# One hybrid transformer layer with dilated attention, retention and gated feed-forward

A Trainium2 kernel in Tile, and a series of changes to it. Each change is traced through the code, then its result is given.

The kernel runs in phases: adaptive normalisation and input projection, retention, dilated attention, the sample rows' mixing, the output projection and the feed-forward, with DRAM tiles such as `d_r`, `d_qk` and `d_v` carrying data between them. Operands of the large matmuls are split into a float32r high part and a remainder, and TensorE accumulates the products in PSUM. In `phase_in`, twelve jobs of eight steps each load and split weight pieces, run `gemm`, and let `evac` turn the result into stores, while `pend` holds split query and key tiles until `qk_T` transposes them. A store queued by `later` is issued by the second `tick` after it, which for a store queued within a step is the `tick` of the following step. Tile gives out the pool slots and orders accesses to a tile by the order of the code.

## The inputs

The reference program's inputs, by name, type and shape:

~~~text
x_prompt: float32 [1, 2048, 1024]
x_sample: float32 [8, 4, 1024]
cache_attn_k: float32 [1, 8, 2048, 8, 64]
cache_attn_v: float32 [1, 8, 2048, 8, 64]
state_ret: float32 [1, 8, 4, 64, 128]
c_prompt: float32 [1, 1024]
c_sample: float32 [8, 1024]
w_ada: float32 [1, 1024, 6144]
b_ada: float32 [1, 6144]
norm1_g: float32 [1, 1024]
w_in: float32 [1, 1024, 3072]
w_out: float32 [1, 1024, 1024]
norm2_g: float32 [1, 1024]
w_gate: float32 [1, 1024, 2816]
w_up: float32 [1, 1024, 2816]
w_down: float32 [1, 2816, 1024]
final_g: float32 [1024]
~~~

## The kernel

This version passes the check below. Parts that the changes do not touch are left out, as marked.

~~~python
from contextlib import ExitStack
import concourse.bass as bass
import concourse.tile as tile
from concourse import mybir
from concourse._compat import with_exitstack
F32 = mybir.dt.float32
F32R = mybir.dt.float32r
AF = mybir.ActivationFunctionType
ALU = mybir.AluOpType
PSUM = bass.MemoryType.PSUM
DRAM = bass.MemoryType.DRAM
T, DM, NS, NB, NT4 = 2048, 1024, 32, 8, 4
HD, NAH, NRH, RV = 64, 8, 4, 128
DFF, NFF = 2816, 22
EPS = 1e-6
NEG = -1.0e30
HT = 1024
VW = 132
LOG_G = [__import__("math").log1p(-(2.0 ** (-5.0 - h))) for h in range(NRH)]
def _gpow(h, n):
    import math
    return float(math.exp(n * LOG_G[h]))
def _constants():
# ... lines 24 to 41 left out
    rfreq = np.power(10000.0, -lin.astype(np.float64)).astype(f)
    def rot(pos):
        out = np.zeros((len(pos), 2, 3, 2, 32), f)
        for i, fr in enumerate((rfreq, afreq)):
# ... lines 46 to 93 left out
def hybrid_step(ctx: ExitStack, tc: tile.TileContext, i: dict, o: dict):
    nc = tc.nc
    pe, act, dve, pool, sp = nc.tensor, nc.scalar, nc.vector, nc.gpsimd, nc.sync
    def f32(ap):
        return ap.bitcast(F32)
    def rr(ap):
        return ap.bitcast(F32R)
    def dma(dst, src):
        sp.dma_start(f32(dst) if dst.dtype == F32R else dst, f32(src) if src.dtype == F32R else src)
    stores = [[], []]
    def later(dst, src):
        stores[1].append((dst, src))
    def tick():
        for a in stores[0]:
            dma(*a)
        stores[0], stores[1] = stores[1], []
    def settle():
        tick()
        tick()
    uid = [0]
    def phase():
        s = ExitStack()
        def pools(name, bufs, space=None):
            uid[0] += 1
            kw = {} if space is None else {"space": space}
            return s.enter_context(tc.tile_pool(name=f"{name}{uid[0]}", bufs=bufs, **kw))
        return s, pools
    const = ctx.enter_context(tc.tile_pool(name="const", bufs=1))
    dram = ctx.enter_context(tc.tile_pool(name="dram", bufs=1, space=DRAM))
    d_g = dram.tile([9, 2, DM], F32, name="d_g")
    d_qk = [[dram.tile([512, T], F32R, name=f"d_qk{a}{b}") for b in range(2)] for a in range(2)]
    d_v = dram.tile([T, NAH, VW], F32R, name="d_v")
    d_r = dram.tile([T, 1536], F32, name="d_r")
    d_mix = [dram.tile([1024, T], F32R, name=f"d_mix{a}") for a in range(2)]
    d_x1 = dram.tile([T, DM], F32, name="d_x1")
    d_h2 = [dram.tile([DM, T + NS], F32R, name=f"d_h2{a}") for a in range(2)]
    d_mx = [dram.tile([3, T], F32, name=f"d_mx{h}") for h in range(NAH)]
    d_den = [dram.tile([2, T], F32, name=f"d_den{h}") for h in range(NAH)]
    d_x1s = dram.tile([NS, DM], F32, name="d_x1s")
    d_zs = dram.tile([NS, 3072], F32, name="d_zs")
    ident = const.tile([128, 128], F32, name="ident")
    identr = const.tile([128, 128], F32R, name="identr")
    nhalf = const.tile([128, 4], F32, name="nhalf")
    zero = const.tile([128, 64], F32, name="zero")
    modA = [const.tile([128, 8, 9], F32, name=f"modA{n}") for n in range(2)]
    modB = [const.tile([128, 8, 9], F32, name=f"modB{n}") for n in range(2)]
    ng = [const.tile([128, 8], F32, name=f"ng{n}") for n in range(2)]
    csT = const.tile([128, 8, 9], F32, name="csT")
    mixs = const.tile([128, 8, 64], F32R, name="mixs")
    def rstd_of(dst, ssum, n, tmp):
        dve.tensor_scalar(tmp, ssum, 1.0 / n, EPS, ALU.mult, ALU.add)
        w = dst.shape[-1]
        pool.tensor_tensor(dst, tmp, nhalf[0:dst.shape[0], 0:w], ALU.pow)
    def rotate(dst, src, tab, kind, tmp_pool, np_, name):
        t1 = tmp_pool.tile([np_, 512], F32, tag="rt1", name="rt1")
        t2 = tmp_pool.tile([np_, 512], F32, tag="rt2", name="rt2")
        if kind == 0:
            cos, sin, nsin = (tab[:, 0, j].rearrange("p v (o d) -> p v o d", o=1) for j in range(3))
            v = lambda a: a.rearrange("p (v g d) -> p v g d", v=2, d=32)
            hv = lambda a, k: a.rearrange("p (v g k d) -> p v g k d", v=2, k=2, d=32)[:, :, :, k, :]
            dve.tensor_tensor(v(t1), v(src), cos.to_broadcast([np_, 2, 8, 32]), ALU.mult)
            dve.tensor_tensor(hv(t2, 0), hv(src, 1), nsin.to_broadcast([np_, 2, 4, 32]), ALU.mult)
            dve.tensor_tensor(hv(t2, 1), hv(src, 0), sin.to_broadcast([np_, 2, 4, 32]), ALU.mult)
        else:
            s = 1 if kind == 1 else 0
            cos, sin, nsin = (tab[:, 0, j, s].rearrange("p (o d) -> p o d", o=1) for j in range(3))
            v = lambda a: a.rearrange("p (g d) -> p g d", d=32)
            hv = lambda a, k: a.rearrange("p (g k d) -> p g k d", k=2, d=32)[:, :, k, :]
            dve.tensor_tensor(v(t1), v(src), cos.to_broadcast([np_, 16, 32]), ALU.mult)
            dve.tensor_tensor(hv(t2, 0), hv(src, 1), nsin.to_broadcast([np_, 8, 32]), ALU.mult)
            dve.tensor_tensor(hv(t2, 1), hv(src, 0), sin.to_broadcast([np_, 8, 32]), ALU.mult)
        pool.tensor_tensor(dst, t1, t2, ALU.add)
# ... lines 166 to 173 left out
    def phase_in():
        st, P = phase()
        with st:
# ... lines 177 to 184 left out
            xnp = P("xnp", 2)
            rotp = P("rotp", 3)
            zp = P("zp", 3)
            zhp = P("zhp", 2)
            stg = P("stg", 2)
            psz = P("psz", 4, PSUM)
            pst = P("pst", 4, PSUM)
            rots = one.tile([NS, 2, 3, 2, 32], F32, name="rots")
            cin = xp.tile([128, DM], F32, tag="x", name="cin")[0:9]
            hsT = one.tile([128, 8, 64], F32R, name="hsT")
            mods = one.tile([9, 512], F32, name="mods")
            bada = xnp.tile([128, 2, 512], F32, tag="xn", name="bada")[0:9]
            bada2 = xnp.tile([128, 2, 512], F32, tag="xn", name="bada2")[0:9]
# ... lines 198 to 201 left out
            for n in range(4):
                for q in range(4):
                    t = hT.tile([128, 2, 512], F32, tag="hh" if q % 2 == 0 else "hl", name="adar")
# ... lines 205 to 213 left out
            dve.tensor_copy(identr, ident)
            jobs = [(hf, c) for hf in range(2) for c in range(6)]
            pieces = [(j, p) for j in range(len(jobs)) for p in range(8)]
            raws, whls = {}, {}
            nload, nsplit = [0], [0]
            def load_next():
                if nload[0] < len(pieces):
                    j, p = pieces[nload[0]]
                    nload[0] += 1
                    n = jobs[j][1]
                    t = wraw.tile([128, 512], F32, tag="raw", name="raw")
                    dma(t, i["w_in"][0, p * 128:(p + 1) * 128, n * 512:(n + 1) * 512])
                    raws[j, p] = t
            def split_next(eng=None):
                if nsplit[0] < len(pieces):
                    j, p = pieces[nsplit[0]]
                    nsplit[0] += 1
                    if p == 0:
                        whls[j] = [whl.tile([128, 8, 512], F32R, tag=f"w{a}", name=f"w{a}") for a in range(2)]
                    hi, lo = whls[j]
                    t = raws.pop((j, p))
                    act.copy(hi[:, p], t)
                    (eng or pool).tensor_tensor(lo[:, p], t, f32(hi[:, p]), ALU.subtract)
            def ada_chunk(n):
                ps = psz.tile([128, 512], F32, tag="z", name="adaps")
                for k in range(8):
                    pe.matmul(ps[0:9, :], csT[:, k, :], adar[4 * n + k // 2][:, k % 2], start=(k == 0), stop=(k == 7))
                seg = n // 2
                m = mods
                dve.tensor_tensor(m, ps[0:9, :], (bada, bada2)[seg][:, n % 2], ALU.add)
                pt = pst.tile([128, 512], F32, tag="T", name="adaT")
                v = pt[:, 0:36].rearrange("p (k c) -> p k c", c=9)
                for k in range(4):
                    pe.transpose(v[:, k, :], m[:, k * 128:(k + 1) * 128], ident[0:9, 0:9])
                ada_put(seg, n % 2, v)
            xts = {}
            def load_x(t):
                xts[t] = xp.tile([128, DM], F32, tag="x", name="x")
                dma(xts[t], i["x_prompt"][0, t * 128:(t + 1) * 128, :])
            hTs = {}
            xns = {}
            def norm1a(t):
                x = xts.pop(t)
                xn = xnp.tile([128, DM], F32, tag="xn", name="xn")
                s3 = sm.tile([128, 3], F32, tag="s3", name="s3")
                act.activation(xn, x, AF.Square, accum_out=s3[:, 0:1])
                rstd_of(s3[:, 2:3], s3[:, 0:1], DM, s3[:, 1:2])
                dve.tensor_scalar(xn, x, s3[:, 2:3], None, ALU.mult)
                xns[t] = xn
            def norm1b(t):
                xn = xns.pop(t)
                h = tp.tile([128, 8, 128], F32, tag="h", name="h")
                for g in range(2):
                    pt = pst.tile([128, 512], F32, tag="T", name="xT")
                    for k in range(4):
                        pe.transpose(pt[:, k * 128:(k + 1) * 128], xn[:, (4 * g + k) * 128:(4 * g + k + 1) * 128], ident)
                    for k in range(4):
                        kk = 4 * g + k
                        dve.tensor_scalar(h[:, kk], pt[:, k * 128:(k + 1) * 128], modA[0][:, kk, 0:1], modB[0][:, kk, 0:1],
                                          ALU.mult, ALU.add)
                hh = hT.tile([128, 8, 128], F32R, tag="hh", name="hh")
                hl = hT.tile([128, 8, 128], F32R, tag="hl", name="hl")
                act.copy(hh, h)
                pool.tensor_tensor(hl, h, f32(hh), ALU.subtract)
                hTs[t] = (hh, hl)
            def norm_sample(x, hilo_hi, hilo_lo, which, ppool):
                s3 = sm.tile([128, 3], F32, tag="s3", name="s3")
                xsn = xnp.tile([128, DM], F32, tag="xn", name="xsn")[0:NS]
# ... lines 282 to 284 left out
                pt = ppool.tile([128, 512], F32, tag="T", name="xsT")
# ... lines 286 to 288 left out
                t = tp.tile([128, 8, 128], F32, tag="h", name="hs")
# ... lines 290 to 298 left out
            def qk_out(t, which, z):
                hi = zhp.tile([128, 512], F32R, tag="zhi", name="zhi")
                lo = zhp.tile([128, 512], F32R, tag="zlo", name="zlo")
                act.copy(hi, z)
                pool.tensor_tensor(lo, z, f32(hi), ALU.subtract)
                return t, which, hi, lo
            def qk_T(t, which, hi, lo):
                for a, s in enumerate((hi, lo)):
                    pt = pst.tile([128, 512], F32, tag="T", name="qkT")
                    for k in range(4):
                        pe.transpose(rr(pt[:, k * 128:(k + 1) * 128]), s[:, k * 128:(k + 1) * 128], identr)
                    g = stg.tile([128, 4, 128], F32R, tag=f"g{a}", name=f"g{a}")
                    (act.copy if a == 0 else dve.tensor_copy)(g, pt.rearrange("p (k n) -> p k n", k=4))
                    later(d_qk[which][a][:, t * 128:(t + 1) * 128].rearrange("(k p) n -> p k n", p=128), g)
            def gemm(t, c, j):
                hi, lo = whls[j]
                hh, hl = hTs[t]
                ps = psz.tile([128, 512], F32, tag="z", name="z")
                for k in range(8):
                    pe.matmul(ps, hh[:, k, :], hi[:, k, :], start=(k == 0), stop=False)
                    pe.matmul(ps, hh[:, k, :], lo[:, k, :], start=False, stop=False)
                for k in range(8):
                    pe.matmul(ps, hl[:, k, :], hi[:, k, :], start=False, stop=(k == 7))
                return ps
            def evac(t, c, ps):
                r0 = t * 128
                if c in (0, 3, 4):
                    tab = tabs.pop((t, c))
                if c == 0:
                    z = zp.tile([128, 512], F32, tag="z", name="zq")
                    rotate(z, ps, tab, 0, rp, 128, "r")
                    later(d_r[r0:r0 + 128, 0:512], z)
                elif c == 1:
                    z = zp.tile([128, 512], F32, tag="z", name="zv")
                    act.copy(z, ps)
                    later(d_r[r0:r0 + 128, 512:1024], z)
                elif c == 2:
                    z = zp.tile([128, 512], F32, tag="z", name="zg")
                    act.activation(z, ps, AF.Silu)
                    later(d_r[r0:r0 + 128, 1024:1536], z)
                elif c in (3, 4):
                    z = zp.tile([128, 512], F32, tag="z", name="zqk")
                    rotate(z, ps, tab, c - 2, rp, 128, "a")
                    if c == 4:
                        later(o["new_k_prompt"][0, 0, r0:r0 + 128].rearrange("p h d -> p (h d)"), z)
                    return qk_out(t, c - 3, z)
                else:
                    z = zp.tile([128, 512], F32, tag="z", name="zav")
                    act.copy(z, ps)
                    later(o["new_v_prompt"][0, 0, r0:r0 + 128].rearrange("p h d -> p (h d)"), z)
                    v = vst[t % 2]
                    zv = z.rearrange("p (h d) -> p h d", d=HD)
                    act.copy(v[:, :, 0:64], zv)
                    pool.tensor_tensor(v[:, :, 66:130], zv, f32(v[:, :, 0:64]), ALU.subtract)
                    later(d_v[r0:r0 + 128], v)
                return None
            tabs = {}
            def load_tab(t, c):
                tab = rotp.tile([128, 1, 3, 2, 32], F32, tag="rot", name="rot")
                dma(tab[:, 0], i["k_rot"][t * 128:(t + 1) * 128, 1 if c else 0])
                tabs[t, c] = tab
            def sample_chunk(c, j):
                hi, lo = whls[j]
                ps = psz.tile([128, 512], F32, tag="z", name="zsps")
                for w_i, w in enumerate((hi, lo)):
                    for k in range(8):
                        pe.matmul(ps[0:64, :], hsT[:, k, :], w[:, k, :], start=(w_i == 0 and k == 0),
                                  stop=(w_i == 1 and k == 7))
                s = zp.tile([128, 512], F32, tag="z", name="zs")[0:NS]
                act.copy(s, ps[32:64, :])
                dve.tensor_tensor(s, ps[0:32, :], s, ALU.add)
                if c in (0, 3, 4):
                    rotate(s, s, rots[:, 1 if c else 0].rearrange("p (o a) v d -> p o a v d", o=1), max(0, c - 2), rp, NS, "s")
                elif c == 2:
                    act.activation(s, s, AF.Silu)
                if c >= 4:
                    later(o[("new_k_sample", "new_v_sample")[c - 4]][0].rearrange("b t h d -> (b t) (h d)"), s)
                later(d_zs[:, c * 512:(c + 1) * 512], s)
            act.activation(cin, cin, AF.Silu)
            pc = pst.tile([128, 512], F32, tag="T", name="cT")
# ... lines 379 to 381 left out
            act.copy(csT, pcv)
            vst = []
            for a in range(2):
                v = one.tile([128, NAH, VW], F32R, name=f"vst{a}")
                dve.tensor_scalar(v[:, :, 64:66], zero[:, 0:16].rearrange("p (h d) -> p h d", d=2), 1.0, None, ALU.add)
                dve.tensor_copy(v[:, :, 130:132], zero[:, 0:16].rearrange("p (h d) -> p h d", d=2))
                vst.append(v)
            load_x(0)
            for p in range(3):
                load_next()
            for n in range(4):
                ada_chunk(n)
                if n == 0:
                    load_x(1)
                if n:
                    for p in range(2 + (n > 1)):
                        load_next()
                        split_next(dve)
            norm1a(0)
            norm1a(1)
            norm1b(0)
            load_x(2)
            dma(rots, i["k_rots"])
            norm1b(1)
            norm1a(2)
            load_x(3)
            load_tab(0, 0)
            pend = []
            for j, (hf, c) in enumerate(jobs):
                for s in range(8):
                    t = hf * 8 + s
                    load_next()
                    tn, cn = (t + 1, c) if s < 7 else (hf * 8, c + 1) if c < 5 else (8, 0)
                    if cn in (0, 3, 4) and not (hf == 1 and c == 5 and s == 7):
                        load_tab(tn, cn)
                    if hf == 0 and c == 0:
                        if s + 3 < 8:
                            norm1a(s + 3)
                        if s + 4 < 8:
                            load_x(s + 4)
                        if s + 2 < 8:
                            norm1b(s + 2)
                    split_next(dve if c == 0 else None)
                    ps = gemm(t, c, j)
                    if len(pend) > 1 or pend and c == 5:
                        qk_T(*pend.pop(0))
                    e = evac(t, c, ps)
                    if e:
                        pend.append(e)
                    if hf == 0 and (c == 4 and s >= 5 or c == 5 and s < 5):
                        load_x(s + 3 if c == 4 else 11 + s)
                    if hf == 0 and c == 4 and s == 7:
                        norm1a(8)
                    if hf == 0 and c == 5:
                        if s < 7:
                            norm1a(9 + s)
                        norm1b(8 + s)
                    tick()
                if hf == 0:
                    if c == 0:
                        xs = xp.tile([128, DM], F32, tag="x", name="xs")[0:NS]
                        dma(xs, i["x_sample"].rearrange("b t d -> (b t) d"))
                        norm_sample(xs, hsT[:, :, 0:32], hsT[:, :, 32:64], 0, pst)
                    sample_chunk(c, j)
                whls.pop(j)
            while pend:
                qk_T(*pend.pop(0))
            settle()
    def retention():
        st, P = phase()
        with st:
            one = P("ro", 1)
            zin = P("rz", 5)
# ... lines 455 to 464 left out
            intra = one.tile([128, 4, 128], F32, name="intra")
            xz = one.tile([128, 2, 4], F32, name="xz")
            rs = one.tile([128, 2, 128], F32, name="rstate")
            cs2 = one.tile([128, 8, 42], F32R, name="cs2")
            S = {}
            apieces = [(n, q) for n in range(4, 12) for q in range(4)]
            araw = []
            def ada_load():
                if apieces:
                    n, q = apieces.pop(0)
                    t = arp.tile([128, 2, 512], F32, tag="r", name="ar")
                    dma(t, i["w_ada"][0, q * 256:(q + 1) * 256, n * 512:(n + 1) * 512].rearrange("(k p) n -> p k n", p=128))
                    araw.append((n, q, t))
            A = {}
            def ada_split():
                if not araw:
                    return
                n, q, t = araw.pop(0)
                hi = ahl.tile([128, 2, 512], F32R, tag="h", name="ah")
                lo = ahl.tile([128, 2, 512], F32R, tag="l", name="al")
                act.copy(hi, t)
                dve.tensor_tensor(lo, t, f32(hi), ALU.subtract)
                A.setdefault("q", []).append((n, q, hi, lo))
                if q == 0:
                    b = amod.tile([9, 512], F32, tag="b", name="ab")
                    dma(b, i["b_ada"][:, n * 512:(n + 1) * 512].to_broadcast([9, 512]))
                    A[n] = b
            def ada_mm():
                if not A.get("q"):
                    return
                n, q, hi, lo = A["q"].pop(0)
                if q == 0:
                    A["ps"] = pD.tile([128, 512], F32, tag="d", name="adaps")
                ps = A["ps"]
                for k in range(2):
                    pe.matmul(ps[0:42, :], cs2[:, 2 * q + k, :], hi[:, k], start=(q == 0 and k == 0), stop=False)
                    pe.matmul(ps[0:42, :], cs2[:, 2 * q + k, :], lo[:, k], start=False, stop=(q == 3 and k == 1))
                if q == 3:
                    m = amod.tile([9, 512], F32, tag="m", name="am")
                    act.copy(m, ps[32:41, :])
                    dve.tensor_tensor(m, ps[0:9, :], m, ALU.add)
                    dve.tensor_tensor(m, m, A.pop(n), ALU.add)
                    if n // 2 in (2, 5):
                        later(d_g[:, n // 6, 512 * (n % 2):512 * (n % 2) + 512], m)
                    else:
                        A["T"] = (n, m)
            def ada_T():
                if "T" not in A:
                    return
                n, m = A.pop("T")
                pt = pT.tile([128, 512], F32, tag="T", name="adaT")
# ... lines 516 to 519 left out
            def s0(c):
                z = zin.tile([128, 1536], F32, tag="z", name="rz")
                dma(z, d_r[c * 128:(c + 1) * 128, :])
                S[c] = {"z": z}
            def s1(c):
                d = S[c]
                z = d["z"]
                qx = wk.tile([128, 256], F32, tag="qx", name="qx")
                kz = wk.tile([128, 256], F32, tag="kz", name="kz")
# ... lines 529 to 532 left out
                qk = wk.tile([128, 4, 128], F32, tag="qk", name="qk")
                pt = pT.tile([128, 512], F32, tag="T", name="rT")
# ... lines 535 to 538 left out
                if c:
                    qxT = wk.tile([128, 2, 128], F32, tag="qxT", name="qxT")
                    pt = pT.tile([128, 512], F32, tag="T", name="rT2")
# ... lines 542 to 545 left out
            def s2(c):
                d = S[c]
                sc = [pS.tile([128, 2, 128], F32, tag=f"s{e}", name=f"rsc{e}") for e in range(2)]
                for h in range(4):
                    pr, off = h // 2, 64 * (h % 2)
                    pe.matmul(sc[h % 2][:, pr], d["qk"][off:off + 64, 2 + pr, :], d["qk"][off:off + 64, pr, :], start=True, stop=True)
                ss = wk.tile([128, 4, 128], F32, tag="sc", name="sc")
                for e in range(2):
                    dve.tensor_tensor(ss[:, e::2], sc[e], intra[:, e::2], ALU.mult)
                d["sc"] = ss
                up = pU.tile([128, 2, 256], F32, tag="u", name="ru")
                for pr in range(2):
                    pe.matmul(up[:, pr], d["kz"][:, pr * 128:(pr + 1) * 128], d["z"][:, 512 + pr * 256:768 + pr * 256], start=True,
                              stop=True)
                d["up"] = up
            def s3(c):
                d = S[c]
                op2 = [pO.tile([128, 2, 128], F32, tag=f"o{e}", name=f"rop{e}") for e in range(2)]
                op = [op2[h % 2][:, h // 2] for h in range(4)]
                for h in range(4):
                    pr, off = h // 2, 64 * (h % 2)
                    pe.matmul(op[h], d["sc"][:, h], d["z"][:, 512 + h * 128:640 + h * 128], start=True, stop=(c == 0))
                    if c:
                        pe.matmul(op[h], d["qxT"][off:off + 64, pr, :], rs[off:off + 64, pr, :], start=False, stop=True)
                for h in range(4):
                    pr, off = h // 2, 64 * (h % 2)
                    r = rs[off:off + 64, pr, :]
                    u = d["up"][off:off + 64, pr, off * 2:off * 2 + 128]
                    if c:
                        dve.scalar_tensor_tensor(r, r, _gpow(h, 128), u, ALU.mult, ALU.add)
                    else:
                        dve.tensor_copy(r, u)
                st4 = smr.tile([128, 3, 4], F32, tag="st4", name="st4")
                y = wk.tile([128, 4, 128], F32, tag="y", name="ry")
                for h in range(4):
                    act.activation(y[:, h], op[h], AF.Square, accum_out=st4[:, 0, h:h + 1])
                rstd_of(st4[:, 2], st4[:, 0], RV, st4[:, 1])
                for h in range(4):
                    dve.scalar_tensor_tensor(y[:, h], op[h], st4[:, 2, h:h + 1], d["z"][:, 1024 + h * 128:1152 + h * 128],
                                             ALU.mult, ALU.mult)
                d["y"] = y
            def s4(c):
                d = S.pop(c)
                pt = pT.tile([128, 512], F32, tag="T", name="ryT")
                for h in range(4):
                    pe.transpose(pt[:, h * 128:(h + 1) * 128], d["y"][:, h], ident)
                v = pt.rearrange("p (k n) -> p k n", k=4)
                hi = wk.tile([128, 4, 128], F32R, tag="yh", name="yh")
                lo = wk.tile([128, 4, 128], F32R, tag="yl", name="yl")
                act.copy(hi, v)
                dve.tensor_tensor(lo, v, f32(hi), ALU.subtract)
                for a, s in enumerate((hi, lo)):
                    later(d_mix[a][0:512, c * 128:(c + 1) * 128].rearrange("(k p) n -> p k n", p=128), s)
            s0(0)
# ... lines 600 to 610 left out
            for s in range(16 + 3):
# ... lines 612 to 618 left out
                if 2 <= s < 18:
                    s3(s - 2)
                if 1 <= s < 17:
                    s2(s - 1)
# ... lines 623 to 627 left out
                if s + 3 < 16:
                    s0(s + 3)
            while araw or A.get("q") or "T" in A:
                ada_T()
                ada_split()
# ... lines 633 to 635 left out
    def attention():
        st, P = phase()
        with st:
# ... lines 639 to 653 left out
            mask = one.tile([128, 256], F32, name="mask")
            perm = one.tile([128, 3, 128], F32, name="perm")
            dma(mask, i["k_mask"])
            dma(perm, i["k_perm"])
            H = {}
            def load_qk(h):
                d = H.setdefault(h, {})
                ks = qkp.tile([128, T], F32R, tag="k", name="kst")
                qh = qkp.tile([128, T], F32R, tag="qh", name="qhh")
                ql = qkp.tile([128, T], F32R, tag="ql", name="qll")
# ... lines 664 to 670 left out
                d["m"] = sts.tile([128, 48], F32, tag="m", name="m")
            def load_v(h, which):
                d = H[h]
                v = (v16p if which == 16 else vp).tile([128, 16, VW], F32R, tag=f"v{which}", name=f"v{which}")
# ... lines 675 to 685 left out
            def unit(k):
                if k < 16:
                    return 16, k, 32 + k
                b, j = divmod(k - 16, 8)
                if j < 4:
                    return 1, 4 * b + j, 4 * b + j
                return 4, (b, j - 4), 16 + 4 * b + (j - 4)
            def cols(dil, u):
                if dil == 16:
                    return 4 * (u % 4) + u // 4, 16, False
                if dil == 1:
                    return 128 * u, 1, u > 0
                return 512 * u[0] + u[1], 4, u[0] > 0
            def p1(h, ks_):
                d = H[h]
                ps = pS.tile([128, 512], F32, tag="s", name="aS")
                st = sp_.tile([128, 512], F32, tag="S", name="S")
# ... lines 703 to 720 left out
            def stats(h):
                d = H[h]
                m = d["m"]
                pt = pM.tile([128, 512], F32, tag="M", name="mT")
                pe.matmul(pt[0:16, 0:128], m[:, 0:16], perm[:, 0], start=True, stop=True)
                pe.matmul(pt[0:16, 128:256], m[:, 32:48], ident, start=True, stop=True)
                mt = st1.tile([16, 256], F32, tag="mt", name="mt")
                dve.tensor_copy(mt, pt[0:16, 0:256])
                pt4 = pM.tile([128, 512], F32, tag="M", name="mT4")
                for b in range(4):
                    pe.matmul(pt4[0:4, b * 128:(b + 1) * 128], m[:, 16 + 4 * b:20 + 4 * b], perm[:, 1], start=True, stop=True)
                mt4 = st1.tile([4, 512], F32, tag="mt4", name="mt4")
# ... lines 733 to 737 left out
                r1 = st1.tile([16, 2, 128], F32, tag="r1", name="r1")
                r16 = st1.tile([16, 2, 128], F32, tag="r16", name="r16")
                r4 = st1.tile([4, 2, 512], F32, tag="r4", name="r4")
# ... lines 741 to 745 left out
            def stats2(h):
                d = H[h]
                r1, r16, r4, mt, mt4 = d.pop("r")
                mm = st1.tile([16, 2, 128], F32, tag="mm", name="mm")
                mm4 = st1.tile([4, 512], F32, tag="mm4", name="mm4")
# ... lines 751 to 759 left out
                pt = pM.tile([128, 512], F32, tag="M", name="mB")
# ... lines 761 to 764 left out
                nm = sts.tile([128, 48], F32, tag="nm", name="nm")
# ... lines 766 to 774 left out
            def groups():
                for g in range(4):
                    yield [4 * g, 4 * g + 1, 4 * g + 2, 4 * g + 3]
                for g in range(16):
                    yield [16 + 2 * g, 17 + 2 * g]
            def g0(h, ks):
                d = H[h]
                for k in ks:
                    s, n = d["S"][k]
                    mc = unit(k)[2]
                    act.activation(s, s, AF.Exp, bias=d["nm"][:, mc:mc + 1])
            def g1(h, ks):
                d = H[h]
                pt = pP.tile([128, 512], F32, tag="P", name="aP")
# ... lines 789 to 799 left out
            def g1e(slots, pt, off):
                hi = ptp.tile([128, 512], F32R, tag="ph", name="ph")
                lo = ptp.tile([128, 512], F32R, tag="pl", name="pl")
                act.copy(hi[:, 0:off], pt[:, 0:off])
                dve.tensor_tensor(lo[:, 0:off], pt[:, 0:off], f32(hi[:, 0:off]), ALU.subtract)
                return slots, hi, lo
            def g2(h, gi, slots, hi, lo):
                d = H[h]
                if gi == 0:
                    d["y"] = yp.tile([66, T], F32, tag="y", name="y")
                dil0 = unit(slots[0][0])[0]
                if dil0 == 16 or (gi - 4) % 4 == 0:
                    d["acc"] = pA.tile([128, 512], F32, tag="A", name="acc")
# ... lines 813 to 844 left out
            def fin1(h):
                d = H[h]
                dma(d_den[h][0:1, :], d["y"][64:65, :])
                t = fin.tile([128, 16], F32, tag="dn", name="dn")
                dma(t, d_den[h][0].rearrange("(p n) -> p n", n=16))
                d["dn"] = t
# ... lines 851 to 857 left out
            def load_rb(h, q):
                rb = fin.tile([64, 512], F32, tag="rb", name="rb")
                dma(rb, d_den[h][1:2, 512 * q:512 * q + 512].to_broadcast([64, 512]))
                H[h]["rb", q] = rb
            def fin3(h, q):
# ... lines 863 to 865 left out
                hi = fin1p.tile([128, 512], F32R, tag="yh", name="yh")
                lo = fin1p.tile([128, 512], F32R, tag="yl", name="yl")
                yn = fin1p.tile([128, 512], F32, tag="yn", name="yn")
# ... lines 869 to 877 left out
            GR = list(groups())
# ... lines 879 to 882 left out
            NG = len(GR)
            LAG = NG + 4
# ... lines 885 to 928 left out
    def sample_mix():
        st, P = phase()
        with st:
# ... lines 932 to 941 left out
            smask = one.tile([32, 900], F32, name="smask")
            sblk = one.tile([32, 512], F32, name="sblk")
            ssel = one.tile([32, 4], F32, name="ssel")
            sintra = one.tile([32, 4, 32], F32, name="sintra")
            sx = one.tile([32, 9, 4], F32, name="sx")
            qb = [one.tile([128, 4, 8, 8, 4], F32R, name=f"qb{a}") for a in range(2)]
            kn = [one.tile([128, 4, 32], F32R, name=f"kn{a}") for a in range(2)]
            r0 = one.tile([128, 8, 2, 128], F32, name="r0")
            kzb = one.tile([32, 8, 4, 64], F32, name="kzb")
            qx = one.tile([32, 256], F32, name="sqx")
            qz = one.tile([128, 2, 4, 32], F32, name="sqz")
            kTs = one.tile([128, 2, 32], F32, name="skTs")
            scs = one.tile([32, 4, 32], F32, name="scs")
            oT = one.tile([128, 4, 32], F32, name="soT")
            y = one.tile([32, 512], F32, name="sy")
            st4 = one.tile([32, 3, 4], F32, name="sst4")
            zs = one.tile([NS, 2560], F32, name="zs")
# ... lines 959 to 963 left out
            def load_kv(b):
                k = kv.tile([128, 7, 512], F32, tag="k", name="sk")
                v = kv.tile([128, 7, 512], F32, tag="v", name="sv")
# ... lines 967 to 972 left out
                vn = vnp.tile([4, 512], F32, tag="vn", name="vn")
# ... lines 974 to 979 left out
            pt = pT.tile([128, 512], F32, tag="T", name="sqT")
# ... lines 981 to 1000 left out
            pt = pT.tile([128, 512], F32, tag="T", name="srT")
# ... lines 1002 to 1011 left out
            ps = pS.tile([128, 512], F32, tag="s", name="ssc")
# ... lines 1013 to 1015 left out
            po = pS.tile([128, 512], F32, tag="s", name="sop")
# ... lines 1017 to 1022 left out
            pt = pT.tile([128, 512], F32, tag="T", name="soT")
# ... lines 1024 to 1032 left out
            pt = pT.tile([128, 512], F32, tag="T", name="syT")
# ... lines 1034 to 1038 left out
            for b in range(8):
                pu = pS.tile([128, 512], F32, tag="s", name="sup")
# ... lines 1041 to 1049 left out
            B = {}
            py = pY.tile([128, 4, 32], F32, tag="y", name="sY")
            def k_T(b):
                k, v, vn = raw.pop(b)
                kh = kt_p.tile([128, 4, 896], F32R, tag="kh", name="kh")
                kl = kt_p.tile([128, 4, 896], F32R, tag="kl", name="kl")
                vh = vh_p.tile([128, 7, 512], F32R, tag="vh", name="vh")
                vl = vh_p.tile([128, 7, 512], F32R, tag="vl", name="vl")
                for n in range(7):
                    pt = pT.tile([128, 512], F32, tag="T", name="skT")
# ... lines 1060 to 1067 left out
                vnh = vnp.tile([4, 512], F32R, tag="vnh", name="vnh")
                vnl = vnp.tile([4, 512], F32R, tag="vnl", name="vnl")
# ... lines 1070 to 1072 left out
            def scores(b):
                d = B[b]
                S = wk.tile([32, 900], F32, tag="S", name="sS")
                m = wk.tile([32, 4], F32, tag="m", name="sm")
                for hf in range(2):
                    ps = pS.tile([128, 512], F32, tag="s", name="sps")
# ... lines 1079 to 1097 left out
            def values(b):
                d = B.pop(b)
                S = d["S"]
                pt = pT.tile([128, 512], F32, tag="T", name="sPT")
# ... lines 1102 to 1104 left out
                PT = wk.tile([128, 8, 64], F32R, tag="PT", name="PT")
# ... lines 1106 to 1110 left out
                po = pO.tile([128, 512], F32, tag="o", name="spo")
# ... lines 1112 to 1117 left out
                t = wk.tile([32, 512], F32, tag="ot", name="ot")
# ... lines 1119 to 1134 left out
    def phase_out():
        st, P = phase()
        with st:
# ... lines 1138 to 1146 left out
            w = [one.tile([128, 8, DM], F32R, name=f"wo{a}") for a in range(2)]
            g1 = one.tile([128, DM], F32, name="g1b")
            g1s = one.tile([NS, DM], F32, name="g1s")
# ... lines 1150 to 1152 left out
            for k in range(8):
                t = wr.tile([128, DM], F32, tag="r", name="wor")
# ... lines 1155 to 1157 left out
            L = {}
            def load(t):
                m = [mx.tile([128, 8, 128], F32R, tag=f"m{a}", name=f"m{a}") for a in range(2)]
                for a in range(2):
                    dma(m[a], d_mix[a][:, t * 128:(t + 1) * 128].rearrange("(k p) n -> p k n", p=128))
                x = xp.tile([128, DM], F32, tag="x", name="ox")
                dma(x, i["x_prompt"][0, t * 128:(t + 1) * 128, :])
                L[t] = (m, x)
            def stage1(t):
                m, x = L[t]
                x1 = x1p.tile([128, DM], F32, tag="x1", name="x1")
                for c in range(2):
                    cs = slice(c * 512, c * 512 + 512)
                    ps = psz.tile([128, 512], F32, tag="z", name="oz")
# ... lines 1172 to 1179 left out
                xn = x1p.tile([128, DM], F32, tag="xn", name="oxn")
                s3 = smo.tile([128, 3], F32, tag="s3", name="os3")
# ... lines 1182 to 1185 left out
            def stage2(t):
                xn = L.pop(t)
                h = hp.tile([128, 8, 128], F32, tag="h", name="oh")
                hh = hp.tile([128, 8, 128], F32R, tag="hh", name="ohh")
                hl = hp.tile([128, 8, 128], F32R, tag="hl", name="ohl")
                for g in range(2):
                    pt = pst.tile([128, 512], F32, tag="T", name="oT")
# ... lines 1193 to 1202 left out
            def sample():
                x1s = x1p.tile([128, DM], F32, tag="x1", name="x1s")[0:NS]
                for c in range(2):
                    cs = slice(c * 512, c * 512 + 512)
                    ps = psz.tile([128, 512], F32, tag="z", name="ozs")
# ... lines 1208 to 1212 left out
                xs = one.tile([128, DM], F32, name="oxs")[0:NS]
# ... lines 1214 to 1217 left out
                xn = x1p.tile([128, DM], F32, tag="xn", name="oxns")
                s3 = smo.tile([128, 3], F32, tag="s3", name="os3")
# ... lines 1220 to 1222 left out
                pt = pst.tile([128, 512], F32, tag="T", name="oTs")
# ... lines 1224 to 1226 left out
                t = hp.tile([128, 8, 32], F32, tag="hs", name="ohs")
# ... lines 1228 to 1231 left out
                hh = hp.tile([128, 8, 32], F32R, tag="hsh", name="ohsh")
                hl = hp.tile([128, 8, 32], F32R, tag="hsl", name="ohsl")
# ... lines 1234 to 1248 left out
    def phase_ff():
        st, P = phase()
        with st:
# ... lines 1252 to 1264 left out
            g2 = one.tile([128, DM], F32, name="g2b")
            fg = one.tile([128, DM], F32, name="fgb")
            dma(g2, d_g[0:1, 1, :].to_broadcast([128, DM]))
            dma(fg, i["final_g"].rearrange("(o d) -> o d", o=1).to_broadcast([128, DM]))
            CH = {0: [(0, 344), (344, 344), (688, 336)], 1: [(0, 352), (352, 352), (704, 352)]}
            h2 = {}
            def load_h2(hf, c):
                c0, n = CH[hf][c]
                ts = [h2p.tile([128, 8, 352], F32R, tag=f"h{a}{c}", name=f"h{a}{c}") for a in range(2)]
                for a in range(2):
                    dma(ts[a][:, :, 0:n], d_h2[a][:, hf * HT + c0:hf * HT + c0 + n].rearrange("(k p) n -> p k n", p=128))
                h2[c] = ts
# ... lines 1277 to 1283 left out
            def load_next():
                if nl[0] < len(pieces):
                    n, w, p = pieces[nl[0]]
                    nl[0] += 1
                    f = seqf[n][1]
                    if w == "d":
                        t = wdr.tile([128, 512], F32, tag="d", name="dr")
                        dma(t, i["w_down"][0, f * 128:(f + 1) * 128, p * 512:(p + 1) * 512])
                    else:
                        t = wr.tile([128, 4, 128], F32, tag="g", name="gr")
                        src = i["w_gate"] if w == "g" else i["w_up"]
                        dma(t, src[0, p * 512:(p + 1) * 512, f * 128:(f + 1) * 128].rearrange("(k p) n -> p k n", p=128))
                    raw[n, w, p] = t
            def split_next():
                if ns_[0] < len(pieces):
                    n, w, p = pieces[ns_[0]]
                    ns_[0] += 1
                    t = raw.pop((n, w, p))
                    if w == "d":
                        if p == 0:
                            W[n, w] = [wd.tile([128, DM], F32R, tag=f"d{a}", name=f"d{a}") for a in range(2)]
                        hi, lo = (a[:, p * 512:p * 512 + 512] for a in W[n, w])
                    else:
                        hi, lo = W[n, w, p] = [gu.tile([128, 4, 128], F32R, tag=f"g{a}", name=f"g{a}") for a in range(2)]
                    act.copy(hi, t)
                    pool.tensor_tensor(lo, t, f32(hi), ALU.subtract)
            def step():
                load_next()
                split_next()
            FF, FS = {}, {}
            def gate_up(n):
                hf, f = seqf[n]
                g, u = ([W.pop((n, w, p)) for p in range(2)] for w in "gu")
                ff = [ffp.tile([128, HT], F32R, tag=f"f{a}", name=f"f{a}") for a in range(2)]
                for c, (c0, w) in enumerate(CH[hf]):
# ... lines 1319 to 1322 left out
                    for ww in (g, u):
                        ps = psg.tile([128, 512], F32, tag="g", name="fg")
# ... lines 1325 to 1331 left out
                    sg = tp.tile([128, 352], F32, tag="sg", name="sg")
# ... lines 1333 to 1337 left out
                    if np_ < w:
                        fs = ffp.tile([128, 64], F32R, tag="fs", name="fs")
# ... lines 1340 to 1348 left out
            acs = one.tile([64, DM], F32, name="accs")
            def down(n0, nn):
                hf, f0 = seqf[n0]
                ns = list(range(n0, n0 + nn))
                for t in range(8):
                    first = f0 == 0
                    if first:
                        accs[t] = accp.tile([128, DM], F32, tag=f"a{t}", name=f"a{t}")
                    for c in range(2):
                        cs = slice(c * 512, c * 512 + 512)
                        ps = psd.tile([128, 512], F32, tag="d", name="fd")
# ... lines 1360 to 1371 left out
                if hf == 1:
                    for c in range(2):
                        cs = slice(c * 512, c * 512 + 512)
                        ps = psd.tile([128, 512], F32, tag="d", name="fds")
# ... lines 1376 to 1388 left out
            def last_norm(a, x, np_, tag, dst):
                s3 = smf.tile([128, 3], F32, tag="s3", name="fs3")
# ... lines 1391 to 1395 left out
            def finish(hf, t):
                r0 = hf * HT + t * 128
                x = xo.tile([128, DM], F32, tag="x", name="fx")
# ... lines 1399 to 1402 left out
            def finish_s():
                t = xo.tile([128, DM], F32, tag="x", name="fxs")[0:NS]
                g2s = accp.tile([128, DM], F32, tag="a0", name="g2s")[0:NS]
                x1s = accp.tile([128, DM], F32, tag="a1", name="fx1s")[0:NS]
# ... lines 1407 to 1436 left out
_INS = ["x_prompt", "x_sample", "cache_attn_k", "cache_attn_v", "state_ret", "c_prompt", "c_sample", "w_ada", "b_ada",
        "norm1_g", "w_in", "w_out", "norm2_g", "w_gate", "w_up", "w_down", "final_g"]
_OUTS = [("y_prompt", (1, 2048, 1024)), ("y_sample", (8, 4, 1024)), ("new_k_prompt", (1, 1, 2048, 8, 64)),
         ("new_v_prompt", (1, 1, 2048, 8, 64)), ("new_ret_prompt", (1, 1, 4, 64, 128)), ("new_k_sample", (1, 8, 4, 8, 64)),
         ("new_v_sample", (1, 8, 4, 8, 64)), ("new_ret_sample", (1, 8, 4, 64, 128))]
def kernel(**inputs):
# ... lines 1443 to 1447 left out
    def give(key, a):
        a = np.ascontiguousarray(a)
        arrays[f"in_{key}"] = a
        ins[key] = nc.dram_tensor(f"in_{key}", a.shape, mybir.dt.from_np(a.dtype), kind="ExternalInput").ap()
# ... lines 1452 to 1455 left out
    for name, shape in _OUTS:
        outs[name] = nc.dram_tensor(f"out_{name}", shape, F32, kind="ExternalOutput").ap()
# ... lines 1458 to 1462 left out
~~~

## The check

Each version is built for the chip and then run in the instruction-level simulator with its race detector on. The run must end, and the outputs must be finite and agree with the reference within bounds. A version can fail by a data race (a PSUM bank conflict among them), a semaphore race, a deadlock, NaN or inf, wrong values, a read of memory that it has not written, or a refusal by the build. The simulator fills memory that was never written with NaN and refuses most reads of bytes that still belong to an earlier tile. Tile gives a tile its slot at its first write; tiles of one tag take their slots in the order in which the code first writes them, while other ready work may be reordered; a deadlock over slots is found when the kernel is built.

## Change 1, to the kernel above

~~~diff
--- before.py
+++ after.py
@@ -323,7 +323,8 @@
             def evac(t, c, ps):
                 r0 = t * 128
                 if c in (0, 3, 4):
-                    tab = tabs.pop((t, c))
+                    tab = rotp.tile([128, 1, 3, 2, 32], F32, tag="rot", name="rot")
+                    dma(tab[:, 0], i["k_rot"][r0:r0 + 128, 1 if c else 0])
                 if c == 0:
                     z = zp.tile([128, 512], F32, tag="z", name="zq")
                     rotate(z, ps, tab, 0, rp, 128, "r")
@@ -352,11 +353,6 @@
                     pool.tensor_tensor(v[:, :, 66:130], zv, f32(v[:, :, 0:64]), ALU.subtract)
                     later(d_v[r0:r0 + 128], v)
                 return None
-            tabs = {}
-            def load_tab(t, c):
-                tab = rotp.tile([128, 1, 3, 2, 32], F32, tag="rot", name="rot")
-                dma(tab[:, 0], i["k_rot"][t * 128:(t + 1) * 128, 1 if c else 0])
-                tabs[t, c] = tab
             def sample_chunk(c, j):
                 hi, lo = whls[j]
                 ps = psz.tile([128, 512], F32, tag="z", name="zsps")
@@ -387,7 +383,7 @@
                 dve.tensor_copy(v[:, :, 130:132], zero[:, 0:16].rearrange("p (h d) -> p h d", d=2))
                 vst.append(v)
             load_x(0)
-            for p in range(3):
+            for p in range(4):
                 load_next()
             for n in range(4):
                 ada_chunk(n)
@@ -395,37 +391,30 @@
                     load_x(1)
                 if n:
                     for p in range(2 + (n > 1)):
+                        split_next(dve)
                         load_next()
-                        split_next(dve)
             norm1a(0)
             norm1a(1)
             norm1b(0)
             load_x(2)
             dma(rots, i["k_rots"])
-            norm1b(1)
-            norm1a(2)
-            load_x(3)
-            load_tab(0, 0)
             pend = []
             for j, (hf, c) in enumerate(jobs):
                 for s in range(8):
                     t = hf * 8 + s
-                    load_next()
-                    tn, cn = (t + 1, c) if s < 7 else (hf * 8, c + 1) if c < 5 else (8, 0)
-                    if cn in (0, 3, 4) and not (hf == 1 and c == 5 and s == 7):
-                        load_tab(tn, cn)
                     if hf == 0 and c == 0:
                         if s + 3 < 8:
-                            norm1a(s + 3)
-                        if s + 4 < 8:
-                            load_x(s + 4)
+                            load_x(s + 3)
                         if s + 2 < 8:
-                            norm1b(s + 2)
+                            norm1a(s + 2)
+                        if s + 1 < 8:
+                            norm1b(s + 1)
+                    load_next()
                     split_next(dve if c == 0 else None)
                     ps = gemm(t, c, j)
-                    if len(pend) > 1 or pend and c == 5:
+                    e = evac(t, c, ps)
+                    if len(pend) > 1:
                         qk_T(*pend.pop(0))
-                    e = evac(t, c, ps)
                     if e:
                         pend.append(e)
                     if hf == 0 and (c == 4 and s >= 5 or c == 5 and s < 5):
@@ -451,7 +440,7 @@
         st, P = phase()
         with st:
             one = P("ro", 1)
-            zin = P("rz", 5)
+            zin = P("rz", 4)
             wk = P("rw", 3)
             smr = P("rs", 4)
             arp = P("rar", 6)
~~~

The change loads each rotary table inside `evac`, moves the first-half norms and loads to other steps, runs `qk_T` after `evac`, and gives `zin` four buffers. Two things are to be checked: whether a third `zhi`/`zlo` pair can get its `zhp` slot when `evac` precedes the `qk_T` that frees one, and whether `s0(s + 3)` can get a `zin` slot while earlier chunks still await `s3`.

`zhp` has two buffers per tag. In `c == 3` of the first half, steps 0 and 1 each append a pair without a `qk_T`, since `len(pend) > 1` is tested before the append. At step 2 `act.copy(hi, z)` finds both slots held, and `qk_T(*pend.pop(0))` comes after it in the code. That call takes step 0's pair: its eight transposes read `hi`, `lo` and `identr`, all written earlier, into two of four `pst` buffers. The Trainium skill ("Trainium Architecture — The Big Picture") gives each engine its own instruction stream, so these TensorE transposes do not stand behind the waiting ScalarE copy. They free the slot, and the copy proceeds. The second half starts with one pair left in `pend`, so the same wait begins there at step 1 and ends the same way.

`z` of chunk c is last read in `s3(c)`, at iteration c + 2. At `s0(s + 3)`, chunks s-1 to s+2 hold all four `zin` slots, so the load waits for `s3(s - 1)` in iteration s+1. That function calls no `dma` and reads only `rs`, the constant `nhalf` and chunk s-1's tiles; `s2(s - 1)` made `sc` and `up` before this load. Nothing it needs depends on the waiting load, so the slot comes free each round.

Verdict: it passes the check.

Result: the version passed the check.

## Change 2, on top of change 1

~~~diff
--- before.py
+++ after.py
@@ -185,7 +185,6 @@
             xnp = P("xnp", 2)
             rotp = P("rotp", 3)
             zp = P("zp", 3)
-            zhp = P("zhp", 2)
             stg = P("stg", 2)
             psz = P("psz", 4, PSUM)
             pst = P("pst", 4, PSUM)
@@ -297,8 +296,8 @@
                 act.copy(hilo_hi, tf)
                 dve.tensor_tensor(hilo_lo, tf, f32(hilo_hi), ALU.subtract)
             def qk_out(t, which, z):
-                hi = zhp.tile([128, 512], F32R, tag="zhi", name="zhi")
-                lo = zhp.tile([128, 512], F32R, tag="zlo", name="zlo")
+                hi = zp.tile([128, 512], F32R, tag="zhi", name="zhi")
+                lo = zp.tile([128, 512], F32R, tag="zlo", name="zlo")
                 act.copy(hi, z)
                 pool.tensor_tensor(lo, z, f32(hi), ALU.subtract)
                 return t, which, hi, lo
@@ -347,7 +346,7 @@
                     z = zp.tile([128, 512], F32, tag="z", name="zav")
                     act.copy(z, ps)
                     later(o["new_v_prompt"][0, 0, r0:r0 + 128].rearrange("p h d -> p (h d)"), z)
-                    v = vst[t % 2]
+                    v = vst[0]
                     zv = z.rearrange("p (h d) -> p h d", d=HD)
                     act.copy(v[:, :, 0:64], zv)
                     pool.tensor_tensor(v[:, :, 66:130], zv, f32(v[:, :, 0:64]), ALU.subtract)
@@ -377,7 +376,7 @@
                 pe.transpose(pcv[:, k, :], cin[:, k * 128:(k + 1) * 128], ident[0:9, 0:9])
             act.copy(csT, pcv)
             vst = []
-            for a in range(2):
+            for a in range(1):
                 v = one.tile([128, NAH, VW], F32R, name=f"vst{a}")
                 dve.tensor_scalar(v[:, :, 64:66], zero[:, 0:16].rearrange("p (h d) -> p h d", d=2), 1.0, None, ALU.add)
                 dve.tensor_copy(v[:, :, 130:132], zero[:, 0:16].rearrange("p (h d) -> p h d", d=2))
@@ -440,7 +439,7 @@
         st, P = phase()
         with st:
             one = P("ro", 1)
-            zin = P("rz", 4)
+            zin = P("rz", 5)
             wk = P("rw", 3)
             smr = P("rs", 4)
             arp = P("rar", 6)
~~~

The change allocates `zhi` and `zlo` from `zp` instead of `zhp`, keeps one `vst` tile instead of two, and gives `zin` five buffers. Two things are to be checked: whether three `zp` slots per tag cover the `zhi`/`zlo` pairs held in `pend` when `evac` writes another, and whether each `d_v` store queued by `later` is issued before the next `evac` rewrites `vst[0]`.

`zp` has three buffers per tag, so `zhi` and `zlo` own three slots each, apart from tag `z`. `pend` holds at most two pairs when `evac` runs; the new pair is the third, and `qk_T` pops the oldest before the append. Two plus one fits. Five `zin` slots likewise cover chunks s-1 to s+3 at `s0(s + 3)`.

At `c == 5`, `evac` fills `vst[0]` and `later(d_v[r0:r0 + 128], v)` puts the pair of views in `stores[1]`. The `tick()` that ends this step issues only the old `stores[0]`, then moves the pair there. The DMA is emitted by the next step's `tick()`, after `evac` for block t+1 has rewritten columns 0:64 and 66:130 of `vst[0]`.

Tile keeps the code's order on the tile, so rows of block t receive block t+1's values. Blocks 0 to 6 and 8 to 14 are wrong; 7 and 15 escape, because no rewrite precedes their store. `new_v_prompt` comes from `z` and stays right, but attention takes its values in the `VW` layout of `d_v`, so `y_prompt` is wrong.

Verdict: it gives wrong values.

Result: the version gave wrong values.

~~~text
output 0 (1, 2048, 1024): relative error 6.670e-02 (under 2e-2 is asked for); farthest at (0, 2, 867): 7.240804195404053 for 16.764667510986328
output 1 (8, 4, 1024): relative error 1.145e-06 (under 2e-2 is asked for); farthest at (0, 1, 415): 5.5115437507629395 for 5.511582851409912
output 2 (1, 1, 2048, 8, 64): relative error 5.541e-07 (under 2e-2 is asked for); farthest at (0, 0, 400, 2, 60): 3.612065076828003 for 3.612060308456421
output 3 (1, 1, 2048, 8, 64): relative error 5.528e-07 (under 2e-2 is asked for); farthest at (0, 0, 209, 7, 28): -2.3465771675109863 for -2.3465821743011475
output 4 (1, 1, 4, 64, 128): relative error 9.103e-07 (under 2e-2 is asked for); farthest at (0, 0, 3, 27, 10): -9.737119674682617 for -9.737143516540527
[cut]
~~~

## Change 3, on top of change 1

~~~diff
--- before.py
+++ after.py
@@ -409,12 +409,12 @@
                             norm1a(s + 2)
                         if s + 1 < 8:
                             norm1b(s + 1)
+                    split_next(dve if c == 0 else None)
                     load_next()
-                    split_next(dve if c == 0 else None)
                     ps = gemm(t, c, j)
+                    if len(pend) > 1 or pend and c == 5:
+                        qk_T(*pend.pop(0))
                     e = evac(t, c, ps)
-                    if len(pend) > 1:
-                        qk_T(*pend.pop(0))
                     if e:
                         pend.append(e)
                     if hf == 0 and (c == 4 and s >= 5 or c == 5 and s < 5):
@@ -440,7 +440,7 @@
         st, P = phase()
         with st:
             one = P("ro", 1)
-            zin = P("rz", 4)
+            zin = P("rz", 5)
             wk = P("rw", 3)
             smr = P("rs", 4)
             arp = P("rar", 6)
~~~

The change calls `split_next` before `load_next` in each step, runs `qk_T` before `evac` and also drains `pend` during `c == 5`, and gives `zin` five buffers. Two things are to be checked: whether every piece that `split_next` pops from `raws` was put there by an earlier `load_next`, and whether `qk_T` has read the oldest `zhi` and `zlo` before `evac` needs their `zhp` slots.

Before the job loop `load_next` runs 4 times, then 2 + 3 + 3 times paired with as many `split_next` calls, which leaves 12 pieces loaded and 8 split. At step k, counted from 0, of the first 88 steps, `split_next` pops piece 8 + k, while pieces up to 11 + k, or all 96, have been loaded; after that none is left to split. The entry is therefore in `raws`. Unsplit pieces go from four to three and back to four, where load-first reached five, so `wraw` is asked for less. Job j's last piece, 8j + 7, is split one step before its first `gemm`, and job 0's before the loop.

`zhp` has two buffers per tag. In `c == 3`, steps 0 and 1 fill `pend` with two pairs. From step 2 on, `len(pend) > 1` makes `qk_T` transpose the oldest `hi` and `lo` ahead of `evac`, so one pending pair and one new pair meet two slots. At `c == 5`, `evac` returns `None`, and steps 0 and 1 empty `pend`. The popped tuple carries its own `t` and `which`, so `d_qk` columns stay right.

Five `zin` slots hold chunks s-1 to s+3 at `s0(s + 3)`.

Verdict: it passes the check.

Result: the version passed the check.
